# A change to a kernel

A Trainium2 kernel in raw Bass. Each change is traced through the code before it is run; then its result is given, and at the end why.

## The inputs

From the reference program:

~~~python
D_MODEL = 1024
BATCH = 1
SEQ = 256
DEPTH = 2
D_MIX = D_MODEL
POOL_WIDTH = D_MIX // 4
POOL_WINDOWS = (2, 4, 8, 16)
POOL_GROUP_DIM = POOL_WIDTH // len(POOL_WINDOWS)
NSA_WIDTH = D_MIX - POOL_WIDTH
N_Q_HEADS = 8
HEAD_DIM = NSA_WIDTH // N_Q_HEADS
N_KV_GROUPS = 2
HEADS_PER_GROUP = N_Q_HEADS // N_KV_GROUPS
KV_WIDTH = N_KV_GROUPS * HEAD_DIM
N_BRANCHES = 3
CMP_STRIDE = 16
CMP_BLOCK = 2 * CMP_STRIDE
SLC_BLOCK = 64
N_SELECT = 16
WINDOW = 512
Q_BLOCK = 128
D_FF = 2816
D_IN = POOL_WIDTH + NSA_WIDTH + 6 * KV_WIDTH + N_BRANCHES * N_Q_HEADS
ALPHA = (2.0 * DEPTH) ** 0.25
BETA = (8.0 * DEPTH) ** -0.25
LN_EPS = 1e-5
NEG_BIG = -1e30
SEL_BIG = 1e30
GRID_W = 64
CTX_LEN = 256
HEAD_DIM_2 = 64
A_Q_HEADS = 8
A_KV_HEADS = 2
B_HEADS = 4
B_KEY_DIM = 128
B_VAL_DIM = 128
HGRN_CHUNK = 32
C_HEADS = 16
NA_ROWS = 8
NA_COLS = 16
CONV_W = 3
ROPE_THETA = 10000.0
EPS = 1e-6
ATTN_SCALE = HEAD_DIM_2 ** -0.5
HGRN_SCALE = B_KEY_DIM ** -0.5
N_EVEN = (DEPTH + 1) // 2
def setup_inputs(seed=0):
    out = dict(first_inputs(seed))
    for name, value in second_inputs(seed + 1).items():
        if name != "x":
            out[name + "_2"] = value
    return out
def setup_inputs(seed=0):
    import zlib
    import numpy as np
    out = dict(_drawn_inputs(seed))
    spreads = {}
    factors = {'pool_scale': 8.0,
     'cmp_pos_k': 57.01,
     'cmp_pos_v': 8.0,
     'even_q_norm_2': 6.966,
     'even_k_norm_2': 8.0,
     'odd_rpb_2': 8.0,
     'ffn_conv_b_2': 4.206}
    for name, (base, spread) in spreads.items():
        noise = np.random.default_rng([zlib.crc32(name.encode()), seed]).standard_normal(out[name].shape)
        drawn = base * np.exp(spread * noise) if base else spread * noise
        out[name] = jnp.asarray(drawn.astype(out[name].dtype))
    for name, factor in factors.items():
        out[name] = (out[name] * factor).astype(out[name].dtype)
    return out
~~~

## The kernel

This version passes the check below. Parts that the changes do not touch are left out, as marked.

~~~python
from contextlib import ExitStack, contextmanager
import numpy as np
import concourse.bass as bass
from concourse import mybir
class Buffers:
    pass
class Unit:
    def __init__(self, q, key, n, bias, v, out):
        self.q, self.key, self.n, self.bias, self.v, self.out = q, key, n, bias, v, out
class Conv:
    def __init__(self, tap, bias):
        self.tap, self.bias = tap, bias
# ... lines 13 to 18 left out
P = 128
D = 1024
FT = D // P
S = 256
CTX = 256
TT = S // P
DEPTH = 2
D_FF = 2816
NF = D_FF // P
# ... lines 28 to 54 left out
GW = 64
# ... lines 56 to 82 left out
        for tt in range(S):
# ... lines 84 to 127 left out
    def __init__(self, eng, sem, base=0):
        self.eng, self.sem, self.base, self.n = eng, sem, base, 0
# ... lines 130 to 133 left out
def load_ahead(sp, s, ahead):
    for dst, src in ahead:
        sp.dma_start(dst, src).then_inc(s["ahead_in"], 16)
    if ahead:
        sp.wait_ge(s["ahead_in"], 16 * len(ahead))
# ... lines 139 to 204 left out
LN_SEMS = ["tile_done", "ln_stats", "ln_mv", "ln_std", "ln_rstd", "ln_shift", "z0_ready", "z1_ready", "ln_turned"]
def ln_vector(dve, k, s, t, par_g, par_b):
    for tt in range(TT):
# ... lines 208 to 222 left out
    for tt in range(TT):
# ... lines 224 to 234 left out
    for tt in range(TT):
# ... lines 236 to 241 left out
def ln_buffers(nc, ctx):
    def sb(name, shape):
        return ctx.enter_context(nc.sbuf_tensor(f"{name}_{nc.next_id()}", shape, F32))
# ... lines 245 to 252 left out
POST_SEMS = ["tile_done", "po_sq", "po_std", "po_r", "z0_ready", "z1_ready", "po_turned"]
def post_scalar(act, k, s, t):
    for tt in range(TT):
# ... lines 256 to 263 left out
    for tt in range(TT):
# ... lines 265 to 282 left out
def ffn_phase(nc, k, w_gate, w_up, w_down, src, ln=None, conv=None, post=None, mod=None, loaded=None, ahead=(), reloads=False):
# ... lines 284 to 287 left out
    TURNS = (NF - 6) // 2
    MT = 3
    with ExitStack() as ctx:
        def sb(name, shape, dt=F32):
            return ctx.enter_context(nc.sbuf_tensor(f"{name}_{nc.next_id()}", shape, dt))
# ... lines 293 to 301 left out
        h_hi = [sb(f"h_hi{n}", [P, S], F32R) for n in range(2)]
        h_lo = [sb(f"h_lo{n}", [P, S], F32R) for n in range(2)]
# ... lines 304 to 308 left out
        with phase(nc, names) as (block, s):
# ... lines 310 to 396 left out
            def _(act):
# ... lines 398 to 404 left out
                def step(t, n, fixed):
# ... lines 406 to 424 left out
                    act.activation(h_hi[n][:, :], hid[n][:, :], ACT.Copy).then_inc(s["h_hi"], 1)
# ... lines 426 to 435 left out
                def load_mod(half, j):
                    f0 = half * (FT // 2)
                    act.dma_start(wm[:, f0:f0 + FT // 2, :], mod[0](j)[:, f0:f0 + FT // 2, :]).then_inc(s[f"wm{half}_in"], 16)
# ... lines 439 to 450 left out
            def _(pool):
                H = FT // 2
                def turn(j):
                    pool.wait_ge(s["mod_used"], j + 1)
                    for n in range(2):
                        pool.wait_ge(s[f"wm{n}_in"], j * 16 + 16)
# ... lines 457 to 462 left out
                for f in range(FT):
                    pool.wait_ge(s["x_hi"], f + 1)
                    pool.tensor_tensor(x_lo[:, f, :], src(f), x_hi[:, f, :].bitcast(F32), ALU.subtract).then_inc(s["x_lo"], 1)
# ... lines 466 to 470 left out
            def _(dve):
                def lo_gu(n, a, made):
                    dve.wait_ge(s["w_hi"], made)
# ... lines 474 to 476 left out
                def lo_dn(n, made):
                    dve.wait_ge(s["w_hi"], made)
                    dve.tensor_tensor(dn_lo[n][:, :], wdn[n][:, :], dn_hi[n][:, :].bitcast(F32), ALU.subtract).then_inc(s["dn_split"], 1)
                def step(t, n, fixed):
# ... lines 481 to 510 left out
                    dve.wait_ge(s["h_hi"], t + 1)
                    dve.tensor_tensor(h_lo[n][:, :], hid[n][:, :], h_hi[n][:, :].bitcast(F32), ALU.subtract).then_inc(s["h_ready"], 1)
                    if more_dn:
                        lo_dn(1 - n, made + (3 if more_gu else 1))
                    if mod and (fixed == 3 or (n == 0 and (fixed is None or fixed == NF - 4))):
                        latent_mod(t, 1 - n)
                def latent_mod(t, half):
                    dve.wait_ge(s[f"wm{half}_in"], (t - 3 - half) * 8 + 16)
                    if half == 0:
                        dve.wait_ge(s["mod_used"], (t - 3) // 2 + 1)
                    for i in range(FT // 2):
                        f = half * (FT // 2) + i
                        if f == 0:
                            part = dve.tensor_scalar(acc[:, :], wm[:, f, :], k.c_silu[:, f, 0:1], None, ALU.mult)
                        else:
                            dve.wait_ge(s["acc_step"], (t - 3) * (FT // 2) + i)
                            part = dve.scalar_tensor_tensor(acc[:, :], wm[:, f, :], k.c_silu[:, f, 0:1], acc[:, :], ALU.mult, ALU.add)
                        part.then_inc(s["acc_step"], 1)
                if mod:
                    dve.sem_inc(s["mod_used"], 1)
                for f in range(FT):
                    dve.tensor_copy(x_hi[:, f, :], src(f)).then_inc(s["x_hi"], 1)
                for n in range(2):
                    lo_gu(n, 0, 3 * n + 1)
                    lo_gu(n, 1, 3 * n + 2)
                    lo_dn(n, 3 * n + 3)
                tiles(dve, step)
                if ln:
# ... lines 539 to 546 stand in the diff
        def sb(name, shape):
            return ctx.enter_context(nc.sbuf_tensor(f"{name}_{nc.next_id()}", shape, F32R))
# ... lines 549 to 557 stand in the diff
                if ln:
                    for tt in range(TT):
                        for f in range(FT):
                            pe.matmul(k.ps[:, 2 * tt + f // 4, f % 4 * P:(f % 4 + 1) * P], k.x_T[:, f, tt * P:(tt + 1) * P],
                                      k.alpha[:, :], start=(f % 4 == 0), stop=False, skip_group_check=True)
                for n, (y, _) in enumerate(chunks):
                    rows, m = y.shape[0], n % SLOTS
                    pe.wait_ge(s["lo_made"], n + 1)
                    for tt in range(TT):
                        for c in range(2):
                            for p, (a, b) in enumerate(((y_hi, w_hi), (y_hi, w_lo), (y_lo, w_hi))):
                                last = pe.matmul(k.ps[:, 2 * tt + c, :], a[0:rows, m, tt * P:(tt + 1) * P], b[0:rows, m, c * BANK:(c + 1) * BANK],
                                                 start=(n == 0 and p == 0 and not ln), stop=(n == LAST and p == 2), skip_group_check=True)
                        if n == LAST:
                            last.then_inc(s["tile_done"], 1)
                    if n < LAST:
                        last.then_inc(s["chunk_done"], 1)
                turn_tensor(pe, k, s, t.z, s["ln_turned"] if ln else s["po_turned"])
            @block.scalar
            def _(act):
                for n, (y, moving) in enumerate(chunks):
                    rows, m = y.shape[0], n % SLOTS
# ... lines 580 to 585 stand in the diff
                else:
                    post_scalar(act, k, s, t)
            @block.vector
            def _(dve):
                for n, (y, moving) in enumerate(chunks):
                    rows, m = y.shape[0], n % SLOTS
                    dve.wait_ge(s["hi_made"], n + 1)
                    dve.tensor_tensor(y_lo[0:rows, m, :], y, y_hi[0:rows, m, :].bitcast(F32), ALU.subtract)
                    dve.tensor_tensor(w_lo[0:rows, m, :], moving, w_hi[0:rows, m, :].bitcast(F32), ALU.subtract).then_inc(s["lo_made"], 1)
                if ln:
                    ln_vector(dve, k, s, t, *ln)
                else:
                    post_vector(dve, k, s, t, *post)
# ... lines 599 to 604 left out
def mixer1_project(nc, k, m, w, l):
    names = ["w_in", "pool_in", "cmp_in", "pos_in", "tok_done", "tok_used", "feat_done", "feat_used", "q_done", "q_used",
             "pos_turned", "pos_ready", "blocks_ready", "hid_done", "hid_ready", "cmp_done", "band_done", "band_used",
             "mix_done", "gate_ready"]
    with ExitStack() as ctx:
        def sb(name, shape):
            return ctx.enter_context(nc.sbuf_tensor(f"{name}_{nc.next_id()}", shape, F32))
# ... lines 612 to 622 left out
        with phase(nc, names) as (block, s):
            @block.sync
            def _(sp):
                for n, kv in enumerate("kv"):
                    sp.dma_start(pos_rows[:, n, :], w[f"cmp_pos_{kv}"][l]).then_inc(s["pos_in"], 16)
                for dst, src in column_loads(w_q, w["w_in"].rearrange("l (f p) n -> l p f n", p=P)[l], mixer1_columns()[2]):
                    sp.dma_start(dst, src).then_inc(s["w_in"], 16)
# ... lines 630 to 637 left out
            def _(pe):
# ... lines 639 to 658 left out
                pe.wait_ge(s["w_in"], 16)
# ... lines 660 to 692 left out
                for g in range(NG):
                    last = pe.matmul(k.ps[0:NC, 7, g * HD:(g + 1) * HD], hidden[:, 1, g, :], w2[:, 1, :], start=True, stop=True,
                                     skip_group_check=True)
# ... lines 696 to 742 left out
def mixer1_attend(nc, k, m, w, l):
# ... lines 744 to 747 left out
    with ExitStack() as ctx:
        def sb(name, shape):
            return ctx.enter_context(nc.sbuf_tensor(f"{name}_{nc.next_id()}", shape, F32))
# ... lines 751 to 759 left out
        with phase(nc, names) as (block, s):
# ... lines 761 to 780 left out
            def _(pe):
                with pe.Fori(0, HPG) as j:
                    def compressed():
                        pe.wait_ge(s["q_staged"], j * 2 + 2)
                        for u, (g, tt) in enumerate(UNITS):
                            pe.matmul(c_bank[:, u, :], q_st[:, g, tt * P:(tt + 1) * P], m.kc_T[:, g, :], start=True, stop=False,
                                      skip_group_check=True)
# ... lines 788 to 794 left out
                    def scores(u):
# ... lines 796 to 799 left out
                        for b, key in enumerate((m.ks_T, m.kw_T)):
                            pe.matmul(s_bank(u)[:, b, 0:n], q_st[:, g, tt * P:(tt + 1) * P], key[:, g, 0:n], start=True, stop=False,
                                      skip_group_check=True)
                            last = pe.matmul(s_bank(u)[:, b, n - P:n], k.ident[:, :], k.causal[:, :], start=False, stop=True,
                                             skip_group_check=True)
# ... lines 805 to 873 left out
                act.sem_inc(s["o_used"], 2)
# ... lines 875 to 902 left out
def mixer1(nc, k, w, l, m, ffn_ahead):
    with ExitStack() as ctx:
        def sb(name, shape):
            return ctx.enter_context(nc.sbuf_tensor(f"{name}_{nc.next_id()}", shape, F32))
# ... lines 907 to 920 left out
        chunks = [(m.y_pool[:, a, :], m.wo_pool[:, a, :]) for a in range(2)]
        chunks += [(m.o_T[:, h, :], m.wo_att[:, h, :]) for h in range(NH)]
        out_phase(nc, k, chunks, ln=(lambda f: k.col("ln2_g", l * FT + f), lambda f: k.col("ln2_b", l * FT + f)), ahead=ffn_ahead)
# ... lines 924 to 934 left out
def bias_phase(nc, k, b, pick, rpb):
# ... lines 936 to 938 left out
    with ExitStack() as ctx:
        def sb(name, shape):
            return ctx.enter_context(nc.sbuf_tensor(f"{name}_{nc.next_id()}", shape, F32))
# ... lines 942 to 971 left out
def prenorm_phase(nc, k, b, l, ffn, streams, ahead=(), first=False):
# ... lines 973 to 976 left out
    with ExitStack() as ctx:
        def sb(name, shape):
            return ctx.enter_context(nc.sbuf_tensor(f"{name}_{nc.next_id()}", shape, F32))
# ... lines 980 to 982 left out
        with phase(nc, names) as (block, s):
# ... lines 984 to 1012 left out
            def _(pe):
                pe.wait_ge(s["acc_done"], 1)
                for tt in range(NT):
                    last = pe.matmul(k.ps[:, 0, tt:tt + 1], sq[:, 6, tt * P:(tt + 1) * P], k.eps[:, 2:3], start=True, stop=True,
                                     skip_group_check=True)
# ... lines 1018 to 1023 left out
            def _(dve):
# ... lines 1025 to 1044 left out
                for f in range(FT + 1):
                    if f < FT:
                        dve.tensor_tensor(b.h_T[:, f, c0:c0 + n], k.x_T[:, f, c0:c0 + n], k.ps[:, 1, 0:n], ALU.mult).then_inc(s["n_done"], 1)
# ... lines 1048 to 1052 left out
def gqa_buffers(nc, ctx, w):
    def sb(name, shape):
        return ctx.enter_context(nc.sbuf_tensor(f"{name}_{nc.next_id()}", shape, F32))
# ... lines 1056 to 1059 left out
    m.w_in = sb("gqa_w", [P, FT, BQ0])
# ... lines 1061 to 1068 left out
def gqa_project(nc, k, b, m):
    names = ["p_done", "p_used", "copied", "sq_done", "ss_done", "std_done", "step", "rot_done", "turned"]
    NQK = GQ + GKV
    with ExitStack() as ctx:
        def sb(name, shape):
            return ctx.enter_context(nc.sbuf_tensor(f"{name}_{nc.next_id()}", shape, F32))
        sq = sb("qk_sq", [P, NQK * HD2])
        ss, std, r = sb("qk_ss", [P, NQK]), sb("qk_std", [P, NQK]), sb("qk_r", [P, NQK])
        part = [sb(f"rot{n}", [P, NQK, HD2 // 2]) for n in range(4)]
        kd = sb("k_twice", [P, 2 * TT, GKV, 2, HD2])
        with phase(nc, names) as (block, s):
# ... lines 1080 to 1095 left out
            def _(act):
                for tt in range(2 * TT):
                    act.wait_ge(s["p_done"], tt + 1)
                    both = k.ps[:, 2 * (tt % 2):2 * (tt % 2) + 2, :].rearrange("p b n -> p (b n)")
                    act.activation(m.qk[:, tt, :], both[:, 0:NQK * HD2], ACT.Copy).then_inc(s["copied"], 1)
                    act.activation(m.v[:, tt, :], both[:, NQK * HD2:BQ0], ACT.Copy).then_inc(s["p_used"], 1)
# ... lines 1102 to 1111 left out
            def _(dve):
                c = Chain(dve, s["step"])
                half = HD2 // 2
                for tt in range(2 * TT):
# ... lines 1116 to 1122 left out
                    if tt < TT:
                        x1, x2 = qk[:, :, 0:half], qk[:, :, half:HD2]
                        ct, st = (a[:, tt, :].unsqueeze(1).broadcast_to([P, NQK, half]) for a in (m.cos, m.sin))
# ... lines 1126 to 1130 left out
                        c.link(dve.tensor_tensor(x2, part[2][:, :, :], part[3][:, :, :], ALU.add))
# ... lines 1132 to 1135 left out
def soft_tensor(pe, k, s, a, units, base, extra, first_value):
    def scores(u):
        if u >= 3:
            pe.wait_ge(s["e_ready"], base + (u - 2))
        pe.matmul(k.ps[:, a.banks[u % 3], 0:units[u].n], units[u].q, units[u].key, start=True, stop=True).then_inc(s["s_done"], 1)
    def turn(u):
        pe.wait_ge(s["p_ready"], base + (u + 1))
        if u >= 2:
            pe.wait_ge(s["t_ready"], base + (u - 1))
        for c in range(units[u].n // P):
            last = pe.transpose(k.ps[:, 2 + u % 2, c * P:(c + 1) * P], a.e[:, u % 3, c * P:(c + 1) * P], k.ident[:, :])
        last.then_inc(s["t_done"], 1)
    def values(u):
        if u == 0:
            first_value()
        pe.wait_ge(s["t_ready"], base + (u + 1))
        for c, v in enumerate(units[u].v):
            last = pe.matmul(units[u].out, v, a.pt[:, u % 2, c, :], start=(c == 0), stop=(c == len(units[u].v) - 1),
                             skip_group_check=True)
        last.then_inc(s["pv_done"], 1)
    nu = len(units)
    for u in range(nu + 3):
        if u < nu:
            extra(u)
            scores(u)
        if 2 <= u < nu + 2:
# ... lines 1162 to 1168 stand in the diff
            n, bias, bank = units[u].n, units[u].bias, a.banks[u % 3]
            dve.wait_ge(s["s_done"], base + (u + 1))
            if bias is not None:
                part = k.ps[:, bank, 0:S].rearrange("p (r c) -> p r c", c=GW)
                dve.tensor_tensor(part, part, bias, ALU.add).then_inc(s["bias_step"], 1)
                dve.wait_ge(s["bias_step"], base + (u + 1))
            dve.reduce_max(a.nmax[:, u % 3:u % 3 + 1], k.ps[:, bank, 0:n], AX.X, negate=True).then_inc(s["max_ready"], 1)
        if u >= 1:
            v = u - 1
            dve.wait_ge(s["e_ready"], base + (v + 1))
            dve.reciprocal(a.rs[:, v % 3:v % 3 + 1], a.sums[:, v % 3:v % 3 + 1]).then_inc(s["rs_step"], 1)
# ... lines 1180 to 1186 stand in the diff
            n = units[u].n
            act.wait_ge(s["max_ready"], base + (u + 1))
            if u >= 3:
                act.wait_ge(s["t_done"], base + (u - 2))
            act.activation(a.e[:, u % 3, 0:n], k.ps[:, a.banks[u % 3], 0:n], ACT.Exp, bias=a.nmax[:, u % 3:u % 3 + 1],
                           accum_out=a.sums[:, u % 3:u % 3 + 1]).then_inc(s["e_ready"], 1)
        if u >= 2:
            v = u - 2
            n = units[v].n
            act.wait_ge(s["t_done"], base + (v + 1))
# ... lines 1197 to 1202 stand in the diff
        return ctx.enter_context(nc.sbuf_tensor(f"{name}_{nc.next_id()}", shape, F32))
    got = Buffers()
    got.banks = (0, 1, third_bank)
    got.e = sb("soft_e", [P, 3, 2 * S])
    got.pt = sb("soft_pt", [P, 2, 4, P])
    got.nmax = sb("soft_max", [P, 3])
# ... lines 1209 to 1211 left out
def gqa_attend(nc, k, b, m, ahead):
    names = ["q_staged", "q_turned", "q_ready", "o_used", "ahead_in"] + SOFT_SEMS
    NP = GQ // GKV // 2
    with ExitStack() as ctx:
        def sb(name, shape):
            return ctx.enter_context(nc.sbuf_tensor(f"{name}_{nc.next_id()}", shape, F32))
        q_st = sb("gqa_q_st", [P, GKV, 2 * TT, P])
        q_T = sb("gqa_q_T", [P, GKV, S + CTX])
        a = soft_buffers(nc, ctx, 6)
        with phase(nc, names) as (block, s):
            units = []
            for g in range(GKV):
                for hh in range(2):
                    rows = slice(HD2 * hh, HD2 * hh + HD2)
                    for tt in range(2 * TT):
                        first = 0 if tt < TT else TT
                        units.append(Unit(
                            q=q_T[rows, g, tt * P:(tt + 1) * P], key=m.k_T[rows, g, first * P:S + CTX], n=(2 * TT - first) * P, bias=None,
                            v=[m.v[:, c, g * HD2:(g + 1) * HD2] for c in range(first, 2 * TT)],
                            out=k.ps[rows, 4 + g, tt * P:(tt + 1) * P]))
            nu = len(units)
# ... lines 1233 to 1242 left out
            def _(pe):
                with pe.Fori(0, NP) as j:
# ... lines 1245 to 1249 left out
                    def queries(u):
                        if u % (nu // GKV) == 0:
                            pe.wait_ge(s["q_ready"], j * 2 + (u // (nu // GKV) + 1))
                    def outputs():
                        pe.wait_ge(s["o_used"], j * 2 + 2)
                    soft_tensor(pe, k, s, a, units, j * nu, queries, outputs)
            @block.vector
            def _(dve):
                with dve.Fori(0, NP) as j:
                    soft_vector(dve, k, s, a, units, j * nu)
            @block.scalar
            def _(act):
                act.sem_inc(s["o_used"], 2)
                with act.Fori(0, NP) as j:
                    for g in range(GKV):
                        act.wait_ge(s["q_turned"], j * 2 + (g + 1))
                        act.activation(q_T[:, g, :], k.ps[:, 6 + g, :], ACT.Copy, scale=HD2 ** -0.5).then_inc(s["q_ready"], 1)
                    soft_scalar(act, k, s, a, units, j * nu)
                    for g in range(GKV):
                        act.wait_ge(s["pv_done"], j * nu + (g + 1) * (nu // GKV))
# ... lines 1270 to 1281 stand in the diff
        a = soft_buffers(nc, ctx, 5)
        with phase(nc, names) as (block, s):
            w_in = [s["w0_in"], s["w1_in"]]
            cols = odd_columns(w)
            def make_units(j):
                units = []
                for pp in range(2):
                    for hh in range(2):
                        rows = slice(HD2 * hh, HD2 * hh + HD2)
                        for tt in range(TT):
                            bias = None if j is None else b.bias[:, ds(j * 4 + (2 * pp + hh), 1), 2 - 2 * tt:2 - 2 * tt + NROW, :].rearrange(
                                "p a r c -> p (a r) c")
                            units.append(Unit(
                                q=q_T[rows, pp, tt * P:(tt + 1) * P], key=k_T[rows, pp, :], n=S + CTX, bias=bias,
                                v=[v[:, pp, c, rows] for c in range(2 * TT)],
# ... lines 1297 to 1335 stand in the diff
                            pe.wait_ge(s["proj_used"], j * 6 + (3, 6)[u // 2])
# ... lines 1337 to 1350 stand in the diff
                        act.wait_ge(s["proj_done"], j * 6 + (3 * n + 2))
# ... lines 1352 to 1360 stand in the diff
    m = Buffers()
    m.wh = sb("hgrn_w", [P, FT, 5, P])
    m.cum = sb("hgrn_cum", [P, 2, CUM])
    m.lvl = sb("hgrn_lvl", [P, 2, NSC])
    m.gain = sb("hgrn_gain", [P, P])
    loads = [(m.cum[:, :, :], w["c_cum"]), (m.lvl[:, :, :], w["c_lvl"]), (m.gain[:, :], w["hgrn_out_norm_2"].broadcast_to([P, P]))]
    return m, loads + hgrn_loads(m, w, 0)
# ... lines 1368 to 1375 stand in the diff
    NU = 2 * TILES
    UNITS = [(d, tt) for d in range(2) for tt in range(TILES)]
    N9 = NLV + 2
    N8 = NLV + 1
    with ExitStack() as ctx:
        def sb(name, shape):
            return ctx.enter_context(nc.sbuf_tensor(f"{name}_{nc.next_id()}", shape, F32))
# ... lines 1383 to 1404 left out
        with phase(nc, names) as (block, s):
# ... lines 1406 to 1410 left out
            def order(d, stream):
                tiles = (0, 1) if stream == 0 else (2, 3)
# ... lines 1413 to 1418 left out
                return [(c0, c1, key(c0), qry(c1)), (l0, l1, key(l0), qry(l1)),
                        (c0, l0, kx[:, d, :], qry(l0)), (c0, l1, kx[:, d, :], qx[:, d, :]),
                        (c1, l0, key(c1), qry(l0)), (c1, l1, key(c1), qx[:, d, :])]
            @block.sync
            def _(sp):
                with sp.Fori(0, BH - 1) as i:
# ... lines 1425 to 1431 stand in the diff
                body(BH - 1, False)
            @block.tensor
            def _(pe):
                def part(h, n):
                    for f in range(FT):
                        last = pe.matmul(k.ps[:, n, :], wh[:, f, n, :], b.h_T[:, f, :], start=(f == 0), stop=(f == FT - 1))
                    last.then_inc(s["proj_done"], 1)
                def values_and_gates(h):
                    for tt in range(TILES):
                        for f in range(FT):
                            last = pe.matmul(k.ps[:, 3 + tt // 2, tt % 2 * 2 * P:(tt % 2 + 1) * 2 * P], b.h_T[:, f, tt * P:(tt + 1) * P],
                                             wh[:, f, 3:5, :].rearrange("p a n -> p (a n)"), start=(f == 0), stop=(f == FT - 1),
                                             skip_group_check=True)
                        if tt % 2:
                            last.then_inc(s["proj_done"], 1)
                def decays_to_token_major(h):
                    for d in range(2):
                        pe.wait_ge(s["g_ready"], h * 2 + (d + 1))
                        for tt in range(TILES):
                            last = pe.transpose(k.ps[:, 5 + d, tt * P:(tt + 1) * P], g[:, d, tt, :], k.ident[:, :])
                        last.then_inc(s["g_turned"], 1)
                def tiles(i):
                    pe.matmul(k.ps[:, O, :], k.zero[:, :], b.h_T[:, 0, :], start=True, stop=False, skip_group_check=True)
                    pe.wait_ge(s["g_tok"], i * 2 + 2)
                    pe.wait_ge(s["q_ready"], i + 1)
                    pe.wait_ge(s["abs_ready"], i * 2 + 2)
# ... lines 1458 to 1465 left out
                    def scores(u):
# ... lines 1467 to 1471 left out
                        else:
                            pe.wait_ge(s["v_ready"], i * 2 + 2)
                        for n in range(NLV):
                            pe.matmul(SC_PS[:, n * P:(n + 1) * P], kd[:, u % 2, n, :], qd[:, u % 2, n, :], start=True, stop=True,
                                      skip_group_check=True)
                        pe.matmul(SC_PS[:, NLV * P:N8 * P], kk[:, d, tt, :], q[:, tt, :], start=True, stop=True,
                                  skip_group_check=True).then_inc(s["sc_done"], 1)
                    def values(u):
                        d, tt = UNITS[u]
                        pe.wait_ge(s["p_ready"], i * NU + (u + 1))
                        pe.matmul(k.ps[:, O, tt * P:(tt + 1) * P], pr[:, u % 2, :], v[:, tt, :], start=False, stop=False,
                                  skip_group_check=True).then_inc(s["pv_done"], 1)
# ... lines 1484 to 1509 left out
                def body(i, more):
                    tiles(i)
                    if more:
                        pe.wait_ge(s["w_in"], i * 80 + 80)
                        pe.wait_ge(s["e_ready"], i * NU + NU)
                        part(i + 1, 0)
                    cross_scores(i, 0)
                    if more:
                        part(i + 1, 1)
                    cross_scores(i, 1)
                    if more:
                        part(i + 1, 2)
                    cross_values(i)
                    if more:
                        pe.wait_ge(s["masked"], i * NU + NU)
                        values_and_gates(i + 1)
                    turn_out(i)
                    if more:
                        decays_to_token_major(i + 1)
                    pe.wait_ge(s["y_used"], i + 1)
# ... lines 1530 to 1535 left out
            def _(act):
                def queries(h):
                    act.wait_ge(s["proj_done"], h * 5 + 1)
                    act.activation(q[:, :, :].rearrange("p t d -> p (t d)"), k.ps[:, 0, :], ACT.Silu).then_inc(s["q_ready"], 1)
                def keys(h, d):
                    act.wait_ge(s["proj_done"], h * 5 + (2 + d))
                    act.activation(kk[:, d, :, :].rearrange("p t d -> p (t d)"), k.ps[:, 1 + d, :], ACT.Sigmoid, scale=-1.0)
                    act.activation(ab[:, d, :], k.ps[:, 1 + d, :], ACT.Abs).then_inc(s["abs_ready"], 1)
                def softplus(h):
                    act.wait_ge(s["abs_ready"], h * 2 + 2)
# ... lines 1546 to 1577 left out
                def body(i, more):
                    tiles(i)
                    if more:
                        queries(i + 1)
                    cross_scores(i, 0)
                    if more:
                        keys(i + 1, 0)
                    cross_scores(i, 1)
                    if more:
                        keys(i + 1, 1)
                    norm(i)
                    if more:
                        softplus(i + 1)
                        act.wait_ge(s["y_ready"], i + 1)
                        values_and_gates(i + 1)
                    act.wait_ge(s["y_turned"], i + 1)
                    act.activation(b.y_T[:, ds(i + BH, 1), :].rearrange("p a t -> p (a t)"), k.ps[:, O, :], ACT.Copy).then_inc(s["y_used"], 1)
                    if more:
                        decays(i + 1)
# ... lines 1597 to 1604 left out
            def _(pool):
                with pool.Fori(0, BH) as i:
                    pool.wait_ge(s["abs_ready"], i * 2 + 2)
# ... lines 1608 to 1616 left out
            def _(dve):
                def queries(h):
                    dve.wait_ge(s["q_ready"], h + 1)
                    q_all = q[:, :, :].rearrange("p t d -> p (t d)")
                    dve.tensor_scalar(q_all, q_all, HGRN_SCALE, None, ALU.mult).then_inc(s["q_scaled"], 1)
                def decays(h):
                    for d in range(2):
                        dve.wait_ge(s["soft_step"], h * 4 + (3 + d))
                        dve.scalar_tensor_tensor(g[:, d, :, :].rearrange("p t d -> p (t d)"), k.ps[:, 1 + d, :], 0.0, ab[:, d, :], ALU.min,
                                                 ALU.subtract).then_inc(s["g_ready"], 1)
                def gates(h):
                    dve.wait_ge(s["v_ready"], h * 2 + 2)
                    dve.tensor_tensor(sg[:, :, :], sg[:, :, :], gain[:, :].unsqueeze(1).broadcast_to([P, TILES, P]), ALU.mult).then_inc(s["gate_ready"], 1)
                def tiles(i):
                    dve.wait_ge(s["q_scaled"], i + 1)
# ... lines 1632 to 1660 left out
                def norm(i):
# ... lines 1662 to 1664 left out
                    dve.wait_ge(s["gate_ready"], i + 1)
# ... lines 1666 to 1669 left out
                def body(i, more):
                    tiles(i)
                    cross_operands(i)
                    if more:
                        queries(i + 1)
                    norm(i)
                    if more:
                        decays(i + 1)
                        gates(i + 1)
# ... lines 1679 to 1681 left out
                heads(dve, body)
def second_block(nc, k, w):
    with ExitStack() as ctx:
        def sb(stack, name, shape):
            return stack.enter_context(nc.sbuf_tensor(f"{name}_{nc.next_id()}", shape, F32))
        b = Buffers()
        b.h_T = sb(ctx, "h_T", [P, FT, S + CTX])
        b.y_T = sb(ctx, "y_T", [P, FT, S + CTX])
        b.mod = k.mod
        def ffn(l, st, ahead=()):
            up = w["ffn_w_up_2"][l].rearrange("(f p) (a i n) -> a i p f n", p=P, a=2, n=P)
            weights = up[0], up[1], w["ffn_w_down_2"][l].rearrange("(i p) n -> i p n", p=P)
            conv = Conv(
                tap=lambda n, i, a: k.par[:, ds(i + (conv_col(l, n) + a * NF), 1)],
                bias=lambda i, a: k.par[:, ds(i + (PAR["conv_b"] + l * CT + a * NF), 1)])
            with ExitStack() as inner:
                tiles = first_tiles(nc, inner)
# ... lines 1699 to 1720 stand in the diff
            half = GW // 2
            pick = [a[0:2 * 32, :, :].rearrange("p f t -> p (f t)").rearrange("p (c n) -> p c n", n=P) for a in (b.y_T, b.h_T)]
# ... lines 1723 to 1733 stand in the diff
        def sb(name, shape):
            return ctx.enter_context(nc.sbuf_tensor(f"{name}_{nc.next_id()}", shape, F32))
        k = Buffers()
        k.ps = ctx.enter_context(nc.psum_tensor("ps", [P, 8, BANK], F32))
        k.c_silu = sb("c_silu", [P, FT, 2])
        k.mod = sb("mod", [P, DEPTH, 6 * FT, 2])
        k.x_T = sb("x_T", [P, FT, S + CTX])
# ... lines 1741 to 1758 left out
        def mod_part(l, n):
            cols = w["w_mod_2"][n - 1].rearrange("(f p) (c n) -> c p f n", p=P, n=3 * P)
            return (lambda j: cols[l * 8 + j],
                    lambda j: k.mod[:, n - 1, ds(l * 24 + j * 3, 3), :],
# ... lines 1763 to 1766 left out
        with nc.Fori(0, DEPTH) as l:
# ... lines 1768 to 1770 left out
            with ExitStack() as inner:
                m = Buffers()
                m.w_tok = inner.enter_context(nc.sbuf_tensor("w_in_tok", [P, FT, 256 + 2 * KVW + 3 * NH], F32))
                m.w_keys = inner.enter_context(nc.sbuf_tensor("w_in_keys", [P, FT, 4 * KVW], F32))
                w_in = w["w_in"].rearrange("l (f p) n -> l p f n", p=P)[l]
                tok, keys, _ = mixer1_columns()
                ahead = column_loads(m.w_tok, w_in, tok) + column_loads(m.w_keys, w_in, keys)
                ffn_phase(nc, k, *ffn_weights(1, l), x, ln=norm(1), mod=mod_part(l, 1), loaded=tiles,
                          ahead=[(k.b_gate[0:1, :], w["b_gate"].unsqueeze(1)[l])] + ahead)
                mixer1(nc, k, w, l, m, first_loads(tiles, *ffn_weights(2, l)))
            ffn_phase(nc, k, *ffn_weights(2, l), x, ln=norm(3), mod=mod_part(l, 2), loaded=tiles,
                      ahead=first_loads(tiles, *ffn_weights(1, l * -1 + 1)), reloads=True)
# ... lines 1783 to 1827 left out
~~~

## The check

Each version is built for the chip and then run in the instruction-level simulator with its race detector on. The run must end, and the outputs must be finite and agree with the reference within bounds. A version can fail by a data race, a semaphore race, a deadlock, NaN or inf, wrong values, a read of memory that it has not written, or a refusal by the build. The simulator fills memory that was never written with NaN and refuses most reads of bytes that still belong to an earlier tile.

## Change 1, to the kernel above

~~~diff
--- before.py
+++ after.py
@@ -539,8 +539,8 @@
                     ln_vector(dve, k, s, t_ln, *ln)
                 else:
                     post_vector(dve, k, s, t_ln, *post)
-def out_phase(nc, k, chunks, ln=None, post=None, ahead=()):
-    names = ["hi_made", "lo_made", "chunk_done", "ahead_in"] + (LN_SEMS if ln else POST_SEMS)
+def out_phase(nc, k, chunks, ln=None, post=None, ahead=(), stream=None):
+    names = ["w0_in", "w1_in", "w2_in", "hi_made", "lo_made", "chunk_done", "ahead_in"] + (LN_SEMS if ln else POST_SEMS)
     LAST = len(chunks) - 1
     SLOTS = 3
     with ExitStack() as ctx:
@@ -549,9 +549,17 @@
         w_hi, w_lo = sb("out_w_hi", [P, SLOTS, D]), sb("out_w_lo", [P, SLOTS, D])
         y_hi, y_lo = sb("out_y_hi", [P, SLOTS, S]), sb("out_y_lo", [P, SLOTS, S])
         t = ln_buffers(nc, ctx)
+        if stream is not None:
+            raw = ctx.enter_context(nc.sbuf_tensor(f"out_w_{nc.next_id()}", [P, SLOTS, D], F32))
+            chunks = [(y, raw[:, n % SLOTS, :]) for n, y in enumerate(chunks)]
         with phase(nc, names) as (block, s):
             @block.sync
             def _(sp):
+                if stream is not None:
+                    for n in range(len(chunks)):
+                        if n >= SLOTS:
+                            sp.wait_ge(s["lo_made"], n - SLOTS + 1)
+                        sp.dma_start(raw[:, n % SLOTS, :], stream[n]).then_inc(s[f"w{n % SLOTS}_in"], 16)
                 load_ahead(sp, s, ahead)
             @block.tensor
             def _(pe):
@@ -580,6 +588,8 @@
                     if n >= SLOTS:
                         act.wait_ge(s["chunk_done"], n - SLOTS + 1)
                     act.activation(y_hi[0:rows, m, :], y, ACT.Copy)
+                    if stream is not None:
+                        act.wait_ge(s[f"w{m}_in"], n // SLOTS * 16 + 16)
                     act.activation(w_hi[0:rows, m, :], moving, ACT.Copy).then_inc(s["hi_made"], 1)
                 if ln:
                     ln_scalar(act, k, s, t, *ln)
@@ -1162,7 +1172,7 @@
             turn(u - 2)
         if u >= 3:
             values(u - 3)
-def soft_vector(dve, k, s, a, units, base):
+def soft_vector(dve, k, s, a, units, base, side=lambda u: None):
     nu = len(units)
     for u in range(nu + 1):
         if u < nu:
@@ -1180,7 +1190,8 @@
             dve.wait_ge(s["rs_step"], base + (v + 1))
             e = a.e[:, v % 3, 0:units[v].n]
             dve.tensor_scalar(e, e, a.rs[:, v % 3:v % 3 + 1], None, ALU.mult).then_inc(s["p_ready"], 1)
-def soft_scalar(act, k, s, a, units, base):
+            side(v)
+def soft_scalar(act, k, s, a, units, base, side=lambda u: None):
     nu = len(units)
     for u in range(nu + 2):
         if u < nu:
@@ -1197,6 +1208,7 @@
             if v >= 2:
                 act.wait_ge(s["pv_done"], base + (v - 1))
             act.activation(a.pt[:, v % 2, 0:n // P, :].rearrange("p c t -> p (c t)"), k.ps[:, 2 + v % 2, 0:n], ACT.Copy).then_inc(s["t_ready"], 1)
+            side(v)
 SOFT_SEMS = ["s_done", "bias_step", "max_ready", "e_ready", "rs_step", "p_ready", "t_done", "t_ready", "pv_done"]
 def soft_buffers(nc, ctx, third_bank):
     def sb(name, shape):
@@ -1270,12 +1282,16 @@
                         act.activation(b.y_T[:, ds(j + g * NP, 1), :].rearrange("p a t -> p (a t)"), k.ps[:, 4 + g, :], ACT.Copy).then_inc(s["o_used"], 1)
 def odd_columns(w):
     return w["odd_w_qkv_2"][0].rearrange("(f p) (a i n) -> i a p f n", p=P, a=3, n=P)
-def odd_attend(nc, k, b, w, wq, ahead):
-    names = ["ahead_in", "w0_in", "w1_in", "proj_done", "proj_used", "o_used"] + SOFT_SEMS
+def odd_attend(nc, k, b, w, wq):
+    names = ["h_hi", "h_lo", "w0_in", "w1_in", "w_hi", "w_lo", "proj_done", "proj_used", "o_used"] + SOFT_SEMS
     NPAIR = CH // 2
+    TURNS = NPAIR // 2
+    PARTS = [(n, part) for n in range(2) for part in range(3)]
     with ExitStack() as ctx:
-        def sb(name, shape):
-            return ctx.enter_context(nc.sbuf_tensor(f"{name}_{nc.next_id()}", shape, F32))
+        def sb(name, shape, dt=F32):
+            return ctx.enter_context(nc.sbuf_tensor(f"{name}_{nc.next_id()}", shape, dt))
+        h_hi, h_lo = sb("odd_h_hi", [P, FT, S + CTX], F32R), sb("odd_h_lo", [P, FT, S + CTX], F32R)
+        w_hi, w_lo = ([sb(f"odd_w_{x}{n}", [P, 3, FT, P], F32R) for n in range(2)] for x in ("hi", "lo"))
         q_T = sb("odd_q_T", [P, 2, S])
         k_T = sb("odd_k_T", [P, 2, S + CTX])
         v = sb("odd_v", [P, 2, 2 * TT, P])
@@ -1297,39 +1313,39 @@
                                 out=k.ps[rows, 4, pp * S + tt * P:pp * S + (tt + 1) * P]))
                 return units
             nu = len(make_units(None))
+            def turns(eng, body):
+                with eng.Fori(0, TURNS - 1) as j:
+                    body(j, True)
+                body(TURNS - 1, False)
             @block.sync
             def _(sp):
-                def load(i, n):
-                    for part in range(3):
-                        sp.dma_start(wq[n][:, part, :, :], cols[i, part]).then_inc(w_in[n], 16)
                 for n in range(2):
                     sp.sem_inc(w_in[n], 48)
-                with sp.Fori(0, NPAIR // 2 - 1) as j:
+                with sp.Fori(0, TURNS - 1) as j:
                     for n in range(2):
-                        sp.wait_ge(s["proj_done"], j * 6 + (3 * n + 3))
-                        load(j * 2 + (n + 2), n)
-                load_ahead(sp, s, ahead)
+                        sp.wait_ge(s["w_lo"], j * 6 + (3 * n + 3))
+                        for part in range(3):
+                            sp.dma_start(wq[n][:, part, :, :], cols[j * 2 + (n + 2), part]).then_inc(w_in[n], 16)
             @block.tensor
             def _(pe):
-                with pe.Fori(0, NPAIR // 2) as j:
-                    for n in range(2):
-                        pe.wait_ge(w_in[n], j * 48 + 48)
+                def body(j, more):
+                    for i, (n, part) in enumerate(PARTS):
+                        pe.wait_ge(s["w_lo"], j * 6 + (i + 1))
                         if n == 1:
-                            pe.wait_ge(s["proj_used"], j * 6 + 1)
-                        for f in range(FT):
-                            last = pe.matmul(k.ps[:, 6, 0:S], wq[n][:, 0, f, :], b.h_T[:, f, 0:S], start=(f == 0), stop=(f == FT - 1))
-                        last.then_inc(s["proj_done"], 1)
-                        if n == 1:
-                            pe.wait_ge(s["proj_used"], j * 6 + 2)
-                        for f in range(FT):
-                            last = pe.matmul(k.ps[:, 7, :], wq[n][:, 1, f, :], b.h_T[:, f, :], start=(f == 0), stop=(f == FT - 1))
-                        last.then_inc(s["proj_done"], 1)
-                        if n == 1:
-                            pe.wait_ge(s["proj_used"], j * 6 + 3)
-                        for tt in range(2 * TT):
+                            pe.wait_ge(s["proj_used"], j * 6 + (part + 1))
+                        hl = ((w_hi, h_hi), (w_hi, h_lo), (w_lo, h_hi))
+                        if part < 2:
+                            to = S + part * CTX
                             for f in range(FT):
-                                last = pe.matmul(k.ps[:, 5, tt * P:(tt + 1) * P], b.h_T[:, f, tt * P:(tt + 1) * P], wq[n][:, 2, f, :],
-                                                 start=(f == 0), stop=(f == FT - 1), skip_group_check=True)
+                                for p, (wt, h) in enumerate(hl):
+                                    last = pe.matmul(k.ps[:, 6 + part, 0:to], wt[n][:, part, f, :], h[:, f, 0:to],
+                                                     start=(f == 0 and p == 0), stop=(f == FT - 1 and p == 2))
+                        else:
+                            for tt in range(2 * TT):
+                                for f in range(FT):
+                                    for p, (wt, h) in enumerate(hl):
+                                        last = pe.matmul(k.ps[:, 5, tt * P:(tt + 1) * P], h[:, f, tt * P:(tt + 1) * P], wt[n][:, 2, f, :],
+                                                         start=(f == 0 and p == 0), stop=(f == FT - 1 and p == 2), skip_group_check=True)
                         last.then_inc(s["proj_done"], 1)
                     def pair(u):
                         if u == 0 or u == 2:
@@ -1337,14 +1353,30 @@
                     def outputs():
                         pe.wait_ge(s["o_used"], j + 1)
                     soft_tensor(pe, k, s, a, make_units(None), j * nu, pair, outputs)
+                pe.wait_ge(s["h_lo"], FT)
+                turns(pe, body)
             @block.vector
             def _(dve):
-                with dve.Fori(0, NPAIR // 2) as j:
-                    soft_vector(dve, k, s, a, make_units(j), j * nu)
+                def split(i, turn):
+                    n, part = PARTS[i]
+                    dve.wait_ge(s["w_hi"], turn * 6 + (i + 1))
+                    dve.tensor_tensor(w_lo[n][:, part, :, :], wq[n][:, part, :, :], w_hi[n][:, part, :, :].bitcast(F32),
+                                      ALU.subtract).then_inc(s["w_lo"], 1)
+                def body(j, more):
+                    soft_vector(dve, k, s, a, make_units(j), j * nu, lambda u: split(u - 2, j + 1) if more and u >= 2 else None)
+                for f in range(FT):
+                    dve.wait_ge(s["h_hi"], f + 1)
+                    dve.tensor_tensor(h_lo[:, f, :], b.h_T[:, f, :], h_hi[:, f, :].bitcast(F32), ALU.subtract).then_inc(s["h_lo"], 1)
+                for i in range(len(PARTS)):
+                    split(i, 0)
+                turns(dve, body)
             @block.scalar
             def _(act):
-                act.sem_inc(s["o_used"], 1)
-                with act.Fori(0, NPAIR // 2) as j:
+                def split(i, turn):
+                    n, part = PARTS[i]
+                    act.wait_ge(w_in[n], turn * 48 + 48)
+                    act.activation(w_hi[n][:, part, :, :], wq[n][:, part, :, :], ACT.Copy).then_inc(s["w_hi"], 1)
+                def body(j, more):
                     for n in range(2):
                         act.wait_ge(s["proj_done"], j * 6 + (3 * n + 1))
                         act.activation(q_T[:, n, :], k.ps[:, 6, 0:S], ACT.Copy, scale=HD2 ** -0.5).then_inc(s["proj_used"], 1)
@@ -1352,9 +1384,15 @@
                         act.activation(k_T[:, n, :], k.ps[:, 7, :], ACT.Copy).then_inc(s["proj_used"], 1)
                         act.wait_ge(s["proj_done"], j * 6 + (3 * n + 3))
                         act.activation(v[:, n, :, :].rearrange("p t d -> p (t d)"), k.ps[:, 5, :], ACT.Copy).then_inc(s["proj_used"], 1)
-                    soft_scalar(act, k, s, a, make_units(None), j * nu)
+                    soft_scalar(act, k, s, a, make_units(None), j * nu, lambda u: split(u, j + 1) if more and u < len(PARTS) else None)
                     act.wait_ge(s["pv_done"], j * nu + nu)
                     act.activation(b.y_T[:, ds(j * 2, 2), 0:S], k.ps[:, 4, :].rearrange("p (a t) -> p a t", a=2), ACT.Copy).then_inc(s["o_used"], 1)
+                act.sem_inc(s["o_used"], 1)
+                for f in range(FT):
+                    act.activation(h_hi[:, f, :], b.h_T[:, f, :], ACT.Copy).then_inc(s["h_hi"], 1)
+                for i in range(len(PARTS)):
+                    split(i, 0)
+                turns(act, body)
 def hgrn_buffers(nc, ctx, w):
     def sb(name, shape):
         return ctx.enter_context(nc.sbuf_tensor(f"{name}_{nc.next_id()}", shape, F32))
@@ -1368,8 +1406,8 @@
 def hgrn_loads(m, w, i):
     cols = w["even_w_in_2"][0][:, BQ0:BQ0 + 5 * BH * P].rearrange("(f p) (a i n) -> i a p f n", p=P, a=5, n=P)
     return [(m.wh[:, :, part, :], cols[i, part]) for part in range(5)]
-def hgrn_phase(nc, k, b, w, m, ahead):
-    names = ["ahead_in", "w_in", "proj_done", "q_ready", "q_scaled", "gate_ready", "abs_ready", "soft_step", "g_ready", "v_ready", "g_turned",
+def hgrn_phase(nc, k, b, w, m):
+    names = ["w_in", "proj_done", "q_ready", "q_scaled", "gate_ready", "abs_ready", "soft_step", "g_ready", "v_ready", "g_turned",
              "g_tok", "cum_done", "e_ready", "qk_q", "qk_k", "sc_done", "masked", "p_ready", "pv_done", "x_ready", "x_done", "x_used",
              "o_done", "sq_done", "std_done", "r_step", "y_ready", "y_turned", "y_used"]
     TILES = 2 * TT
@@ -1425,7 +1463,6 @@
                     sp.wait_ge(s["proj_done"], i * 5 + 5)
                     for dst, src in hgrn_loads(m, w, i + 1):
                         sp.dma_start(dst, src).then_inc(s["w_in"], 16)
-                load_ahead(sp, s, ahead)
             def heads(eng, body):
                 with eng.Fori(0, BH - 1) as i:
                     body(i, True)
@@ -1699,22 +1736,19 @@
                 prenorm_phase(nc, k, b, l, True, [st], first_loads(tiles, *weights))
                 ffn_phase(nc, k, *weights, lambda f: b.h_T[:, f, st * S:(st + 1) * S], conv=conv,
                           post=(lambda f: b.mod[:, l, 5 * FT + f, st:st + 1], st * S), loaded=tiles, ahead=ahead)
-        def project_out(l, wo, streams):
+        def project_out(l, name, streams):
             for st in streams:
-                chunks = [(b.y_T[:, f, st * S:(st + 1) * S], wo[:, f, :]) for f in range(FT)]
-                out_phase(nc, k, chunks, post=(lambda f: b.mod[:, l, 2 * FT + f, st:st + 1], st * S))
-        def out_loads(wo, name):
-            return [(wo[:, :, :], w[name][0].rearrange("(f p) n -> p f n", p=P))]
+                out_phase(nc, k, [b.y_T[:, f, st * S:(st + 1) * S] for f in range(FT)], stream=w[name][0].rearrange("(f p) n -> f p n", p=P),
+                          post=(lambda f: b.mod[:, l, 2 * FT + f, st:st + 1], st * S))
         with ExitStack() as outer:
-            wo = sb(outer, "w_out2", [P, FT, D])
             hgrn, hgrn_ahead = hgrn_buffers(nc, outer, w)
             with ExitStack() as inner:
                 m, gqa_ahead = gqa_buffers(nc, inner, w)
                 prenorm_phase(nc, k, b, 0, False, [0, 1], gqa_ahead, first=True)
                 gqa_project(nc, k, b, m)
                 gqa_attend(nc, k, b, m, hgrn_ahead)
-            hgrn_phase(nc, k, b, w, hgrn, out_loads(wo, "even_w_out_2"))
-            project_out(0, wo, [0, 1])
+            hgrn_phase(nc, k, b, w, hgrn)
+        project_out(0, "even_w_out_2", [0, 1])
         ffn(0, 0)
         with ExitStack() as outer:
             b.bias = sb(outer, "na_bias", [P, CH, BIAS_ROWS, GW])
@@ -1723,11 +1757,10 @@
             rpb, rpb_loads = bias_rows(nc, outer, w)
             ffn(0, 1, rpb_loads + [(pick[n], w["c_pick"][:, n * half:(n + 1) * half, :]) for n in range(2)])
             bias_phase(nc, k, b, lambda c: pick[c // half][:, c % half, :], rpb)
-            wo = sb(outer, "w_out2", [P, FT, D])
             wq = [sb(outer, f"odd_w{n}", [P, 3, FT, P]) for n in range(2)]
             prenorm_phase(nc, k, b, 1, False, [0, 1], [(wq[n][:, part, :, :], odd_columns(w)[n, part]) for n in range(2) for part in range(3)])
-            odd_attend(nc, k, b, w, wq, out_loads(wo, "odd_w_out_2"))
-            project_out(1, wo, [0])
+            odd_attend(nc, k, b, w, wq)
+        project_out(1, "odd_w_out_2", [0])
         ffn(1, 0)
 def build(nc, w, out):
     with ExitStack() as ctx:
~~~

### Trace

1. Hunks in order.
 - `out_phase` gains `stream`, semaphores `w0_in`..`w2_in`, and `raw` [P, 3, 1024] F32 (12 KiB per partition). Its sync stream loads `raw`, and ScalarE waits `w{m}_in`.
 - `soft_vector` and `soft_scalar` gain `side(v)`.
 - `odd_attend` drops `ahead`. It adds `h_hi`/`h_lo`, per-n `w_hi`/`w_lo`, four semaphores, `turns` and `split`, and three-product projections into banks 6, 7 and 5.
 - `hgrn_phase` drops `ahead_in` and `load_ahead`.
 - `second_block` drops both `wo` buffers and calls `project_out` after `outer` closes.

2. `out_phase` slots. Eight chunks give LAST = 7, since `LAST = len(chunks) - 1` runs on the list of y before it is rebuilt with the same length.
 - n=0,1,2: the DMAs go at once, one to each slot and semaphore. ScalarE waits 0*16+16 = 16.
 - n=3: sync waits `lo_made` >= 1, then refills slot 0. Can an old reader of slot 0 remain? `lo_made` 1 is on the VectorE subtract that reads raw slot 0, and that instruction had waited `hi_made` >= 1, incremented by ScalarE's read. Both reads are over. ScalarE's next wait is `w0_in` >= 32.
 - n=7: slot 1, `lo_made` >= 5, which is chunk 4, the previous user of slot 1. ScalarE waits 2*16+16 = 48 on `w1_in`, the third load there.
 The Trainium skill's DMA page warns that two DMAs in flight on one semaphore can fill each other's count. Here the refill of a slot follows the reader that already waited for the preceding load, so each semaphore has one DMA in flight.

3. The same loop for deadlock: chunk 3 on ScalarE needs `chunk_done` 1 and the DMA, which needs `lo_made` 1. TensorE chunk 0 needs `lo_made` 1, which needs `hi_made` 1. All come from chunk 0, so the chain advances. VectorE reads `moving` with no DMA wait of its own, but `hi_made` comes after ScalarE's `w{m}_in` wait. `stream[n]` is [128, 1024], matching the slot. The mixer1 caller has `stream=None` and still passes pairs.

4. Side work on the odd phase. CH = 16, so NPAIR = 8, TURNS = 4, nu = 2*2*2 = 8. ScalarE's v runs 0..7 and splits at v = 0..5. VectorE's v runs 0..7 and splits v-2 = 0..5 at v = 2..7. Six parts each, equal to PARTS, so both counts advance by 6 a turn. The last turn has `more` False and splits nothing, so `w_hi` and `w_lo` end at 24.

5. Loads of `wq`. `sem_inc(w_in[n], 48)` covers turn 0, whose tiles came through `prenorm_phase`'s ahead list. For j=0, n=0 sync waits `w_lo` >= 3, meaning parts 0..2 of n=0 were subtracted, and ScalarE had read each before `w_hi`. TensorE no longer reads `wq`. Three DMAs bring `w0_in` to 96, and ScalarE's turn-1 split waits 1*48+48 = 96. At j=2 the n=1 wait is 12+6 = 18 and the load is column 2*2+3 = 7, the last pair; turn 3 waits 192. The three DMAs share a semaphore, but the wait is for their total, and the next batch follows `w_lo` of this one.

6. Are `w_hi` and `w_lo` overwritten while TensorE still reads them? ScalarE's turn j+1 splits sit inside `soft_scalar`, after its waits `proj_done` j*6+1 through j*6+6. All projection matmuls of turn j are complete then. VectorE's old reads of `w_hi` preceded `w_lo` j*6+6, which TensorE waited for. VectorE's rewrite of `w_lo` waits `w_hi` (j+1)*6+i+1, so it follows the same `proj_done`. No reader is left.

7. Can the new waits tie a knot? VectorE's `side(v)` waits for ScalarE's split v-2, which ScalarE issues in its iteration u=v.
 - That iteration needs `max_ready` for v, issued in VectorE iteration v, before iteration v+1 that holds `side(v)`.
 - It needs `t_done` for v-2: TensorE's `turn(v-2)` needs `p_ready` v-1, already issued, and `t_ready` from ScalarE iteration v-2.
 - `pv_done` there is for `values(v-4)`.
 Middle trip v=4: VectorE waits split 2; ScalarE iteration 4 needs max 4, turn 2 and values 0; all are upstream. Split 2 also needs `w0_in` for turn j+1, whose DMA waits only on the previous turn's `w_lo`. At v=7 split 5 needs ScalarE iteration 7, again upstream. The graph runs forward.

8. Projections and PSUM. Part 0 writes bank 6 [0:256], part 1 bank 7 [0:512], part 2 bank 5 in four 128-column groups. Each group starts at f=0,p=0 and stops at f=7,p=2, with no other group interleaved, so `start` clearing a whole bank loses no open sum. For n=1 the waits are `proj_used` j*6+1..3. For n=0 of the next turn, `pair(2)` had waited `proj_used` j*6+6, so banks 6 and 7 are drained.
 Bank 5 is also the third score bank: its last score is u=5, read by ScalarE's Exp; TensorE's `turn(5)` waits `p_ready` for unit 5, which follows `e_ready`. That closes the reuse.

9. `q_T`, `k_T`, `v` rewritten next turn: ScalarE has waited `pv_done` j*nu+nu, after every score and value matmul. Bank 4 still goes through `outputs()` and `o_used`.

10. First reads of the new operands. `h_hi` is written by ScalarE per f, `h_lo` by VectorE after `h_hi` f+1, and TensorE waits `h_lo` >= 8 before `turns`. `w_hi` is covered by `w_lo`, since VectorE waits for it. Every matmul takes F32R on both sides with 128 partitions; moving widths are 256, 512 and 128. The subtract reads `h_hi` through `bitcast(F32)`, as elsewhere. All VectorE pairs start at partition 0.

11. Removed blocks. `load_ahead` and `ahead_in` leave `hgrn_phase` and `odd_attend` together; the `wo` buffers have no reader now. `project_out` outside `outer` reads `b.y_T`, which lives in `ctx`, and DRAM weights.

12. Space in `odd_attend`, bytes per partition. GW = 64 and S = 256 give NROW = 4; BIAS_ROWS is left out, and 6 is inferred from the slice 2-2*tt.
 - `x_T`, `h_T`, `y_T` 49152; `mod` and `c_silu` 832; bias 24576; `wq` 24576.
 - `h_hi`/`h_lo` 32768; `w_hi`/`w_lo` 4*12288 = 49152.
 - `q_T` 2048, `k_T` 4096, `v` 4096, `soft_e` 6144, `soft_pt` 4096, small ones under 100.
 The sum is about 201,600. The Trainium skill's SBUF page gives about 208 KiB usable, 212,992, leaving about 11 KB for `k.par`, `rpb`, identity, masks and other constants in left-out lines. The total cannot be closed. `par` at several hundred columns is a few KB, and the 128-wide constants are 512 bytes each, so a fit is likely but not proven.

13. Values: hi*hi + hi*lo + lo*hi omits only lo*lo. Scale and column order are kept, and `make_units(j)` receives an integer on the last turn, as `ds(i + BH, 1)` does in the other peeled loop.

14. Weighing. No ordering fault was found. The riskiest new access is ScalarE's overwrite of `w_hi` inside `soft_scalar`, closed by `act.wait_ge(s["proj_done"], j * 6 + (3 * n + 3))` at n=1. The remaining doubt is SBUF space in the odd phase, a build refusal if the unseen constants exceed about 11 KB. The forecast is a pass.

Verdict before the run: it passes the check (chance of passing: 84 in 100).

### Result

The version passed the check.

## Why change 1 passed

A near version deadlocked:

~~~text
DeadlockException: Deadlock detected!
simulate(): machine quiescent with 17 timeline(s) still parked — deadlock:
  Core 0: DVE waits for ACT, ACT waits for DVE.
  The program has branches, so an instruction said to be still to come may never run.
  Core 0: DVE is stuck at I-12039 (TensorTensor, kernel.py:1363): w_hi_11053 (Sem122) is 6 and must be >= 7. ACT I-12309 (Activation, kernel.py:1378) would add 1, but comes 3 instructions after I-12299
~~~

From that version to this one:

~~~diff
--- before.py
+++ after.py
@@ -1364,5 +1364,5 @@
                                       ALU.subtract).then_inc(s["w_lo"], 1)
                 def body(j, more):
-                    soft_vector(dve, k, s, a, make_units(j), j * nu, lambda u: split(u, j + 1) if more and u < len(PARTS) else None)
+                    soft_vector(dve, k, s, a, make_units(j), j * nu, lambda u: split(u - 2, j + 1) if more and u >= 2 else None)
                 for f in range(FT):
                     dve.wait_ge(s["h_hi"], f + 1)
~~~

The place most likely to break is the cross-engine order inside the softmax. In `soft_vector`, `side(v)` runs in VectorE iteration v+1. In `soft_scalar`, `split(i, ...)` runs in iteration i+2, behind an Exp that waits `max_ready` for unit i+2. The passing line is `split(u - 2, j + 1) if more and u >= 2`. Thus `side(2)` runs in VectorE iteration 3, after the maxima of units 0 to 3, while ScalarE's split 0 needs no maximum later than unit 2's. For a general v, VectorE's wait needs ScalarE iteration v, whose maximum VectorE has already issued.

The near version had `split(u, j + 1) if more and u < len(PARTS)`. There `side(0)` sits in VectorE iteration 1, with only two maxima issued, and waits `w_hi` >= 1*6+1 = 7. ScalarE reaches that seventh increment in iteration 2, after an Exp that needs `max_ready` 3, which VectorE would issue in its own iteration 2. The message agrees: DVE's TensorTensor has `w_hi` at 6 and needs 7, and the Activation that would add 1 lies 3 instructions beyond I-12299, likely the Exp on which ScalarE is held. The rule comes from the code, since each engine's stream is in order, and the message confirms it.

The trace in hindsight. The forecast was right. Step 7 decided it: it placed ScalarE's split v-2 in iteration u=v, and VectorE's maximum for v before `side(v)`. Recounting confirms its cases: at v=4, maximum 4, turn 2 and values 0; at v=7, split 5 and iteration 7.

Also recounted: `w1_in` 48 for chunk 7, `w_lo` 18 and column 7 at j=2, `w0_in` 192 on the last turn, `w_hi` ending at 24, and the space sum of 201,536 bytes before the small tiles.

Step 12 rested on left-out lines, and its BIAS_ROWS of 6 was inferred from a slice. The pass settles that the kernel fits as built; it settles nothing about the chip.

To carry over. When work with a cross-engine wait is slotted into two software-pipelined loops of different depth, find the iteration in which each engine issues its half. Then check that everything the producer needs from the waiting engine up to there, directly or through a third engine, was already issued.
